# A change to a kernel

A Trainium2 kernel in Tile for eight cores. Each change is traced through the code before it is run; then its result is given, and at the end why.

## The inputs

From the reference program:

~~~python
D_MODEL = 1024
BATCH = 1
SEQ = 256
DEPTH = 1
CHUNK = 64
N_META = 16
META_PAD = CHUNK - N_META
DN_HEADS = 4
DN_DK = 128
DN_DV = 128
DN_QK = DN_HEADS * DN_DK
DN_VW = DN_HEADS * DN_DV
SHORT_CONV = 4
CONV_CH = 512
CONV_WIDTH = 31
IN_SIZES = (DN_QK, DN_QK, DN_VW, DN_HEADS, DN_HEADS, DN_VW, 2 * CONV_CH)
IN_COLS = int(sum(IN_SIZES))
IN_SPLITS = [int(i) for i in np.cumsum(IN_SIZES)[:-1]]
N_EXPERTS = 32
TOP_K = 4
D_FF = 1024
SWIGLU_LIMIT = 7.0
SWIGLU_ALPHA = 1.702
MOE_BLOCK = 256
EPS = 1e-6
kernel_name = "hybrid_deltanet_conformer_moe_block"
_drawn_inputs = setup_float32
def setup_float32(seed: int = 0) -> dict:
    key = jax.random.key(0)
    ks = jax.random.split(key, 32)
    f32 = jnp.float32
    nrm = lambda k, shape, scale: jax.random.normal(k, shape, f32) * scale
    gain = lambda k, shape: 1.0 + 0.02 * jax.random.normal(k, shape, f32)
    L = DEPTH
    dt0 = jnp.exp(jax.random.uniform(ks[5], (L, DN_HEADS), f32, np.log(1e-3), np.log(1e-1)))
    return {
        'x': nrm(ks[0], (BATCH, SEQ, D_MODEL), 1.0),
        'meta_tokens': nrm(ks[1], (N_META, D_MODEL), 1.0),
        'norm_mix_g': gain(ks[2], (L, D_MODEL)),
        'w_in': nrm(ks[3], (L, D_MODEL, IN_COLS), D_MODEL ** -0.5),
        'conv_qkv_w': nrm(ks[4], (L, SHORT_CONV, 2 * DN_QK + DN_VW), SHORT_CONV ** -0.5),
        'a_log': jnp.log(jax.random.uniform(ks[6], (L, DN_HEADS), f32, 1.0, 16.0)),
        'dt_bias': dt0 + jnp.log(-jnp.expm1(-dt0)),
        'dn_norm_g': gain(ks[7], (L, DN_DV)),
        'w_dn_out': nrm(ks[8], (L, DN_VW, D_MODEL), DN_VW ** -0.5),
        'b_glu': nrm(ks[9], (L, 2 * CONV_CH), 0.02),
        'conv_dw_w': nrm(ks[10], (L, CONV_WIDTH, CONV_CH), CONV_WIDTH ** -0.5),
        'conv_dw_b': nrm(ks[11], (L, CONV_CH), 0.02),
        'conv_ln_g': gain(ks[12], (L, CONV_CH)),
        'conv_ln_b': nrm(ks[13], (L, CONV_CH), 0.02),
        'w_conv_out': nrm(ks[14], (L, CONV_CH, D_MODEL), CONV_CH ** -0.5),
        'b_conv_out': nrm(ks[15], (L, D_MODEL), 0.02),
        'w_merge': nrm(ks[16], (L, D_MODEL, 2 * D_MODEL), D_MODEL ** -0.5),
        'b_merge': nrm(ks[17], (L, 2 * D_MODEL), 0.02),
        'w_out': nrm(ks[18], (L, D_MODEL, D_MODEL), D_MODEL ** -0.5),
        'norm_ffn_g': gain(ks[19], (L, D_MODEL)),
        'w_router': nrm(ks[20], (L, D_MODEL, N_EXPERTS), D_MODEL ** -0.5),
        'b_router': nrm(ks[21], (L, N_EXPERTS), 0.01),
        'w_gate_up': nrm(ks[22], (L, N_EXPERTS, D_MODEL, 2 * D_FF), D_MODEL ** -0.5),
        'b_gate_up': nrm(ks[23], (L, N_EXPERTS, 2 * D_FF), 0.02),
        'w_down': nrm(ks[24], (L, N_EXPERTS, D_FF, D_MODEL), D_FF ** -0.5),
        'b_down': nrm(ks[25], (L, N_EXPERTS, D_MODEL), 0.02),
        'final_norm_g': gain(ks[26], (D_MODEL,)),
    }
def setup_float32(seed=0):
    import zlib
    import numpy as np
    out = dict(_drawn_inputs(seed))
    spreads = {}
    factors = {'dn_norm_g': 4.301,
     'b_glu': 3.033,
     'conv_ln_g': 2.762,
     'conv_ln_b': 3.141,
     'b_merge': 5.569,
     'b_router': 2.792,
     'b_gate_up': 5.457,
     'b_down': 6.285,
     'final_norm_g': 7.873,
     'b_conv_out': 6.085}
    for name, (base, spread) in spreads.items():
        noise = np.random.default_rng([zlib.crc32(name.encode()), seed]).standard_normal(out[name].shape)
        drawn = base * np.exp(spread * noise) if base else spread * noise
        out[name] = __import__('jax').numpy.asarray(drawn.astype(out[name].dtype))
    for name, factor in factors.items():
        out[name] = (out[name] * factor).astype(out[name].dtype)
    return out
def setup_inputs():
    return {k: jnp.asarray(v).astype(jnp.bfloat16) for k, v in setup_float32(0).items()}
~~~

## The kernel

This version passes the check below. Parts that the changes do not touch are left out, as marked.

~~~python
from concourse import mybir
import concourse.bass as bass
BF = mybir.dt.bfloat16
F16 = mybir.dt.float16
F32 = mybir.dt.float32
U32 = mybir.dt.uint32
A = mybir.ActivationFunctionType
OP = mybir.AluOpType
EX = ("core_a", "core_b", "hbm")
HEAD = ("core_a", "core_b")
GROUPS = [list(range(8))]
NSYNC = mybir.DependencyInfo(mybir.DependencyClass.NoSync, mybir.DependencyReason.DATA)
SYNC = mybir.DependencyInfo(mybir.DependencyClass.Sync, mybir.DependencyReason.DATA)
DEPTH_DMA = 3
CAP = 64
def input_shard_spec():
    return {
        "w_gate_up": (None, EX, None, None),
        "b_gate_up": (None, EX, None),
        "w_down": (None, EX, None, None),
        "b_down": (None, EX, None),
        "w_dn_out": (None, None, EX),
        "w_conv_out": (None, None, EX),
        "b_conv_out": (None, EX),
        "w_out": (None, EX, None),
        "conv_dw_w": (None, None, EX),
        "conv_dw_b": (None, EX),
        "conv_ln_g": (None, EX),
        "conv_ln_b": (None, EX),
        "a_log": (None, HEAD),
        "dt_bias": (None, HEAD),
    }
def kernel(tc, ins, outs):
    nc = tc.nc
    V, S, T, PL = nc.vector, nc.scalar, nc.tensor, nc.gpsimd
    PSUM = bass.MemoryType.PSUM
    nc.allow_low_precision(reason="bf16 working precision").__enter__()
    nc.allow_non_contiguous_dma(reason="column slices").__enter__()
    pid = nc.partition_id()
    head = (pid >> 1).with_bounds(min_val=0, max_val=3)
    half = (pid & 1).with_bounds(min_val=0, max_val=1)
    from contextlib import ExitStack
    st = ExitStack()
    pp = st.enter_context(tc.tile_pool(name="pp", bufs=1))
    we = st.enter_context(tc.tile_pool(name="we", bufs=2))
    evp = st.enter_context(tc.tile_pool(name="evp", bufs=2))
    ps = st.enter_context(tc.tile_pool(name="ps", bufs=4, space=PSUM))
    cnt = [0]
    def psum(tag="ps", dt=F32, w=None):
        cnt[0] += 1
        w = w or (512 if dt == F32 else 1024)
        return ps.tile([128, w], dt, name=f"ps{cnt[0]}", tag=tag)
    def mk(pool, shape, dt, name, **k):
        return pool.tile(shape, dt, name=name, **k)
    pm = tc.tile_pool(name="pm", bufs=1)
    pmx = pm.__enter__()
    p1 = tc.tile_pool(name="p1", bufs=1)
    p1x = p1.__enter__()
    xt = mk(p1x, [128, 2, 1024], BF, "xt")
    xm = mk(p1x, [16, 1024], BF, "xm")
    xsrc = ins["x"][0].rearrange("(t p) d -> p t d", p=128)
    nc.sync.dma_start(xt[:, 0], xsrc[:, 0])
    nc.sync.dma_start(xt[:, 1], xsrc[:, 1])
    nc.sync.dma_start(xm[:], ins["meta_tokens"][:, :])
    wi = ins["w_in"][0].rearrange("(k p) f -> p k f", p=128)
    wm_src = ins["w_merge"][0].rearrange("(k p) f -> p k f", p=128)
    def wslice(name, src, off, n, cols=None, tile=None, lo=0):
        t = tile if tile is not None else mk(p1x, [128, 8, n], BF, name)
        nc.sync.dma_start(t[:, :, lo:lo + n], src[:, :, bass.ds(off, n)])
        return t
    wk = wslice("wk", wi, head * 128 + 512, 128)
    wq = wslice("wq", wi, head * 128, 128)
    wab = mk(p1x, [128, 8, 8], BF, "wab")
    nc.sync.dma_start(wab[:], wi[:, :, 1536:1544])
    wv = wslice("wv", wi, head * 128 + 1024, 128)
    wu = mk(p1x, [128, 8, 128], BF, "wu")
    wslice("wu", wi, pid * 64 + 2056, 64, tile=wu)
    wslice("wu", wi, pid * 64 + 2568, 64, tile=wu, lo=64)
    wgo = wslice("wgo", wi, head * 128 + 1544, 128)
    wma = wslice("wma", wm_src, pid * 128, 128)
    wmb = wslice("wmb", wm_src, pid * 128 + 1024, 128)
    wdn = mk(pp, [128, 4, 128], BF, "wdn")
    nc.sync.dma_start(wdn[:], ins["w_dn_out"][0].rearrange("(h p) f -> p h f", p=128))
    wcv = mk(pp, [128, 8, 128], BF, "wcv")
    nc.sync.dma_start(wcv[64:128], ins["w_conv_out"][0].rearrange("(r p) f -> p r f", p=64))
    wout = mk(pp, [128, 1024], BF, "wout")
    nc.sync.dma_start(wout[:], ins["w_out"][0])
    wr = mk(pp, [128, 8, 32], BF, "wr")
    nc.sync.dma_start(wr[:], ins["w_router"][0].rearrange("(k p) e -> p k e", p=128))
    stg = mk(p1x, [128, 128], BF, "stg")
    V.memset(stg[:], 0.0)
    R_G1, R_G2, R_GF, R_DW = 0, 8, 16, 24
    R_CQ, R_CK, R_CV, R_DNG = 56, 60, 64, 68
    R_B1, R_B2, R_DWB, R_LNG, R_LNB, R_BMA, R_BMB, R_BC = 69, 70, 71, 72, 73, 74, 75, 76
    ld = nc.scalar.dma_start
    ld(stg[R_G1:R_G1 + 8], ins["norm_mix_g"][0].rearrange("(r c) -> r c", c=128))
    cw = ins["conv_qkv_w"][0]
    ld(stg[R_CK:R_CK + 4], cw[:, bass.ds(head * 128 + 512, 128)])
    ld(stg[R_CQ:R_CQ + 4], cw[:, bass.ds(head * 128, 128)])
    ld(stg[R_CV:R_CV + 4], cw[:, bass.ds(head * 128 + 1024, 128)])
    ld(stg[R_DW:R_DW + 31, 64:128], ins["conv_dw_w"][0])
    ld(stg[R_B1:R_B1 + 1, 64:128], ins["b_glu"][0:1, bass.ds(pid * 64, 64)])
    ld(stg[R_B2:R_B2 + 1, 64:128], ins["b_glu"][0:1, bass.ds(pid * 64 + 512, 64)])
    ld(stg[R_DWB:R_DWB + 1, 64:128], ins["conv_dw_b"][0:1, :])
    ld(stg[R_LNG:R_LNG + 1, 64:128], ins["conv_ln_g"][0:1, :])
    ld(stg[R_LNB:R_LNB + 1, 64:128], ins["conv_ln_b"][0:1, :])
    ld(stg[R_BMA:R_BMA + 1], ins["b_merge"][0:1, bass.ds(pid * 128, 128)])
    ld(stg[R_BMB:R_BMB + 1], ins["b_merge"][0:1, bass.ds(pid * 128 + 1024, 128)])
    ld(stg[R_BC:R_BC + 1], ins["b_conv_out"][0:1, :])
    ld(stg[R_DNG:R_DNG + 1], ins["dn_norm_g"][0:1, :])
    ld(stg[R_G2:R_G2 + 8], ins["norm_ffn_g"][0].rearrange("(r c) -> r c", c=128))
    ld(stg[R_GF:R_GF + 8], ins["final_norm_g"].rearrange("(r c) -> r c", c=128))
    ald = mk(pp, [128, 2], BF, "ald")
    ld(ald[:, 0:1], ins["a_log"][0:1, 0:1].to_broadcast([128, 1]))
    ld(ald[:, 1:2], ins["dt_bias"][0:1, 0:1].to_broadcast([128, 1]))
    brt = mk(pp, [32, 32], BF, "brt")
    ld(brt[:], ins["b_router"][0:1, :].to_broadcast([32, 32]))
    xo = mk(p1x, [32, 1024], BF, "xo")
    ld(xo[0:16], ins["x"][0, bass.ds(pid * 16, 16), :])
    ld(xo[16:32], ins["x"][0, bass.ds(pid * 16 + 128, 16), :])
    bgu = mk(pp, [128, 2048], BF, "bgu")
    bdn = mk(pp, [128, 1024], BF, "bdn")
    for e in range(4):
        ld(bgu[32 * e:32 * e + 1], ins["b_gate_up"][0, e:e + 1, :])
        ld(bdn[32 * e:32 * e + 1], ins["b_down"][0, e:e + 1, :])
    gusrc = [ins["w_gate_up"][0, e].rearrange("(k p) f -> p k f", p=128) for e in range(4)]
    dnsrc = [ins["w_down"][0, e].rearrange("(k p) f -> p k f", p=128) for e in range(4)]
    stream = []
    WG, WD = {}, {}
    def wload(tile_ap, src):
        d = nc.sync.dma_start(tile_ap, src)
        if len(stream) >= DEPTH_DMA:
            tc.add_manual_dep(d.ins, stream[-DEPTH_DMA].ins.name, SYNC, reason="pace")
        stream.append(d)
    def load_expert(e, pool):
        WG[e], WD[e] = [], []
        for k in range(8):
            t = pool.tile([128, 2048], BF, name=f"wg{e}_{k}", tag=f"wg{k}")
            wload(t[:], gusrc[e][:, k])
            WG[e].append(t)
        for k in range(4):
            t = pool.tile([128, 2, 1024], BF, name=f"wd{e}_{k}", tag=f"wd{k}")
            wload(t[:], dnsrc[e][:, 2 * k:2 * k + 2])
            WD[e] += [t[:, 0], t[:, 1]]
    load_expert(0, we)
    load_expert(1, we)
    identf = mk(pp, [128, 128], F32, "identf")
    PL.memset(identf[:], 0.0)
    PL.affine_select(out=identf[:], in_=identf[:], compare_op=OP.not_equal, fill=1.0, base=0,
                     pattern=[[-1, 128]], channel_multiplier=1)
    ident = mk(pp, [128, 128], BF, "ident")
    V.tensor_copy(ident[:], identf[:])
    identh = mk(pp, [128, 128], F16, "identh")
    V.tensor_copy(identh[:], identf[:])
    onesb = mk(pp, [128, 128], BF, "onesb")
    V.memset(onesb[:], 1.0)
    onesf = mk(pp, [128, 128], F32, "onesf")
    V.memset(onesf[:], 1.0)
    neghalf = mk(pp, [128, 8], F32, "neghalf")
    V.memset(neghalf[:], -0.5)
    cst = mk(pp, [128, 4], F32, "cst")
    V.memset(cst[:, 0:1], 1e-6)
    V.memset(cst[:, 1:2], -0.5 * 4.852030263919617)
    V.memset(cst[:, 2:3], 1.0)
    def mask(name, pool, pattern_sign, strict, dt=F16):
        m = mk(pool, [128, 128], dt, name)
        PL.memset(m[:], 1.0)
        PL.affine_select(out=m[:], in_=m[:], compare_op=OP.is_gt if strict else OP.is_ge, fill=0.0, base=0,
                         pattern=[[pattern_sign, 128]], channel_multiplier=-pattern_sign)
        return m
    mUs = mask("mUs", pmx, 1, True)
    mUi = mask("mUi", pmx, 1, False)
    mLs = mask("mLs", pmx, -1, True)
    tri = mask("tri", pp, 1, True, BF)
    onesh = mk(pmx, [128, 128], F16, "onesh")
    V.memset(onesh[:], 1.0)
    def blockmask(name, s, off):
        m = mk(pmx, [128, 128], F16, name)
        n = 128 // s
        if off == 0:
            v = m[:].rearrange("p (b c) -> p b c", c=s)
            PL.affine_select(out=v, in_=onesh[:].rearrange("p (b c) -> p b c", c=s), compare_op=OP.is_ge, fill=0.0,
                             base=0, pattern=[[-s, n], [0, s]], channel_multiplier=1)
            PL.affine_select(out=v, in_=v, compare_op=OP.is_ge, fill=0.0, base=s - 1,
                             pattern=[[s, n], [0, s]], channel_multiplier=-1)
        else:
            v = m[:].rearrange("p (b w c) -> p b w c", w=2, c=s)
            n2 = n // 2
            PL.memset(m[:], 0.0)
            PL.affine_select(out=v[:, :, 0], in_=onesh[:].rearrange("p (b w c) -> p b w c", w=2, c=s)[:, :, 0],
                             compare_op=OP.is_ge, fill=0.0, base=-s, pattern=[[-2 * s, n2], [0, s]],
                             channel_multiplier=1)
            PL.affine_select(out=v[:, :, 0], in_=v[:, :, 0], compare_op=OP.is_ge, fill=0.0, base=2 * s - 1,
                             pattern=[[2 * s, n2], [0, s]], channel_multiplier=-1)
        return m
    bd16 = blockmask("bd16", 16, 0)
    low = [blockmask(f"low{s}", s, 1) for s in (16, 32, 64)]
    iota = mk(pp, [128, 64], F32, "iota")
    PL.iota(iota[:], [[1, 64]], base=-1000, channel_multiplier=0, allow_small_or_imprecise_dtypes=True)
    iota32 = mk(pp, [32, 32], F32, "iota32")
    PL.iota(iota32[:], [[1, 32]], base=0, channel_multiplier=0, allow_small_or_imprecise_dtypes=True)
    vps = psum(dt=BF)
    T.transpose(vps[:, 0:128], stg[:], ident[:])
    vec = mk(pp, [128, 128], F32, "vec")
    V.tensor_copy(vec[:], vps[:, 0:128])
    def col(r, lo=0, hi=128):
        return vec[lo:hi, r:r + 1]
    ss = mk(pp, [128, 4], F32, "ss")
    V.memset(ss[:], 1.0)
    hn = mk(p1x, [128, 2, 1024], F16, "hn")
    hm = mk(p1x, [16, 1024], F16, "hm")
    S.activation(hn[:, 0], xt[:, 0], A.Square, accum_out=ss[:, 0:1])
    V.scalar_tensor_tensor(hn[:, 1], xt[:, 1], 1.0, xt[:, 1], op0=OP.mult, op1=OP.mult, accum_out=ss[:, 1:2])
    S.activation(hm[:], xm[:], A.Square, accum_out=ss[0:16, 2:3])
    rs = mk(pp, [128, 4], F32, "rs")
    def rsqrt_cols(dst, src, pool_exp, scale, eps):
        V.tensor_scalar(dst, src, scale, eps, op0=OP.mult, op1=OP.add)
        PL.tensor_tensor(dst, dst, pool_exp, op=OP.pow)
    rsqrt_cols(rs[:, 0:3], ss[:, 0:3], neghalf[:, 0:3], 1.0 / 1024, 1e-6)
    V.tensor_scalar(hm[:], xm[:], rs[0:16, 2:3], None, op0=OP.mult)
    for t in range(2):
        V.tensor_scalar(hn[:, t], xt[:, t], rs[:, t:t + 1], None, op0=OP.mult)
    hnT = mk(p1x, [128, 8, 272], F16, "hnT")
    for k in range(8):
        p = psum(dt=F16)
        T.transpose(p[:, 0:16], hm[:, k * 128:(k + 1) * 128], identh[0:16, 0:16])
        for t in range(2):
            T.transpose(p[:, 16 + 128 * t:144 + 128 * t], hn[:, t, k * 128:(k + 1) * 128], identh[:])
        if k % 2:
            S.activation(hnT[:, k], p[:, 0:272], A.Copy, scale=col(R_G1 + k))
        else:
            V.tensor_scalar(hnT[:, k], p[:, 0:272], col(R_G1 + k), None, op0=OP.mult)
    xTo = mk(pp, [128, 8, 32], BF, "xTo")
    pxo = psum(dt=BF)
    for k in range(8):
        T.transpose(pxo[:, 32 * k:32 * k + 32], xo[:, k * 128:(k + 1) * 128], ident[0:32, 0:32])
    V.tensor_copy(xTo[:], pxo[:, 0:256].rearrange("p (k c) -> p k c", k=8))
    def proj(w, lo=0, hi=128, c0=0, ntok=272):
        p = psum("acc")
        for k in range(8):
            T.matmul(p[lo:hi, 0:ntok], lhsT=w[:, k, c0:c0 + hi - lo], rhs=hnT[:, k, 272 - ntok:272],
                     start=(k == 0), stop=(k == 7))
        return p
    def diag(name, r):
        d = mk(p1x, [128, 4, 128], BF, name)
        for j in range(4):
            PL.tensor_scalar(d[:, j], ident[:], col(r + j), 0.0, op0=OP.mult, op1=OP.add)
        return d
    def conv4(w, dname, r, out):
        p = proj(w)
        xin = mk(p1x, [128, 275], F16, f"xin{dname}")
        V.memset(xin[:, 0:3], 0.0)
        V.tensor_copy(xin[:, 3:275], p[:, 0:272])
        d = diag(dname, r)
        c = psum()
        for j in range(4):
            T.matmul(c[:, 0:272], lhsT=d[:, j], rhs=xin[:, j:j + 272], start=(j == 0), stop=(j == 3))
        PL.memset(out[:, 0:112], 0.0)
        a = S.activation(out[:, 112:384], c[:, 0:272], A.Silu)
        return a
    p1acts = []
    ks = mk(pmx, [128, 384], F16, "ks")
    qs = mk(pmx, [128, 384], F16, "qs")
    vs = mk(pmx, [128, 384], F16, "vs")
    p1acts.append(conv4(wk, "dk", R_CK, ks))
    p1acts.append(conv4(wq, "dq", R_CQ, qs))
    wab_bc = mk(p1x, [128, 8, 2, 128], BF, "wab_bc")
    for j in range(2):
        V.tensor_copy(wab_bc[:, :, j], wab[:, :, bass.ds(head + 4 * j, 1)].to_broadcast([128, 8, 128]))
    pb = proj(wab_bc[:, :, 1])
    bet = mk(pmx, [128, 384], F32, "bet")
    PL.memset(bet[:, 0:112], 0.0)
    p1acts.append(S.activation(bet[:, 112:384], pb[:, 0:272], A.Tanh, scale=0.5))
    V.tensor_scalar(bet[:, 112:384], bet[:, 112:384], 0.5, 0.5, op0=OP.mult, op1=OP.add)
    pa = proj(wab_bc[:, :, 0])
    a_sb = mk(pmx, [128, 272], F32, "a_sb")
    V.tensor_copy(a_sb[:], pa[:, 0:272])
    p1acts.append(conv4(wv, "dv", R_CV, vs))
    u1 = proj(wu, 64, 128, 0)
    u2 = proj(wu, 64, 128, 64)
    hb2 = mk(pp, [128, 1], F32, "hb2")
    V.tensor_scalar(hb2[64:128], col(R_B2, 64), 0.5, None, op0=OP.mult)
    tg = mk(p1x, [128, 272], F32, "tg")
    p1acts.append(S.activation(tg[64:128], u2[64:128, 0:272], A.Tanh, bias=hb2[64:128], scale=0.5))
    x1 = mk(p1x, [128, 272], F32, "x1")
    V.tensor_scalar(x1[64:128], u1[64:128, 0:272], col(R_B1, 64), 0.5, op0=OP.add, op1=OP.mult)
    uin = mk(pmx, [128, 302], F16, "uin")
    V.memset(uin[64:128, 0:30], 0.0)
    V.scalar_tensor_tensor(uin[64:128, 30:302], tg[64:128], 1.0, x1[64:128], op0=OP.add, op1=OP.mult)
    gog = mk(pmx, [128, 256], F32, "gog")
    pgo = proj(wgo, ntok=256)
    p1acts.append(S.activation(gog[:], pgo[:, 0:256], A.Silu))
    V.tensor_scalar(gog[:], gog[:], col(R_DNG), None, op0=OP.mult)
    gpre = mk(pmx, [128, 2, 256], F32, "gpre")
    for j, (w, r) in enumerate(((wma, R_BMA), (wmb, R_BMB))):
        pg = proj(w, ntok=256)
        V.tensor_scalar(gpre[:, j], pg[:, 0:256], col(r), -40.0, op0=OP.add, op1=OP.max)
    tbl = S.preload_act_table_set("natural_log_exp_and_others")
    for a in p1acts:
        tc.add_manual_dep(tbl.ins, a.ins.name, NSYNC, reason="table order")
    p2acts = []
    def act2(*a, **k):
        i = S.activation(*a, **k)
        tc.add_manual_dep(i.ins, tbl.ins.name, NSYNC, reason="table order")
        p2acts.append(i)
        return i
    dw = mk(pmx, [128, 31, 64], BF, "dw")
    for j in range(31):
        PL.tensor_scalar(dw[64:128, j], ident[64:128, 64:128], col(R_DW + j, 64), 0.0, op0=OP.mult, op1=OP.add)
    cps = psum("acc")
    for j in range(31):
        T.matmul(cps[64:128, 0:256], lhsT=dw[64:128, j], rhs=uin[64:128, 16 + j:272 + j],
                 start=(j == 0), stop=(j == 30))
    uc = mk(pmx, [128, 256], F16, "uc")
    V.tensor_scalar(uc[64:128], cps[64:128, 0:256], col(R_DWB, 64), None, op0=OP.add)
    uq = mk(pmx, [128, 256], F16, "uq")
    PL.tensor_tensor(uq[64:128], uc[64:128], uc[64:128], op=OP.mult)
    sps = psum()
    for i, t in enumerate((uc, uq)):
        for h in range(2):
            T.matmul(sps[:, 2 * i + h:2 * i + h + 1], lhsT=t[64:128, 128 * h:128 * h + 128], rhs=onesb[64:128, 0:1],
# ... lines 322 to 329 left out
    p2 = tc.tile_pool(name="p2", bufs=1, reuse_waits="tile")
    p2x = p2.__enter__()
    def l2(src, name, bias):
        sq = mk(p2x, [128, 384], BF, f"sq{name}")
        V.tensor_tensor(sq[:, 112:384], src[:, 112:384], src[:, 112:384], op=OP.mult)
        p = psum()
        T.matmul(p[:, 0:272], lhsT=onesb[:], rhs=sq[:, 112:384], start=True, stop=True)
        r = mk(p2x, [128, 272], F32, f"r{name}")
        act2(r[:], p[:, 0:272], A.Ln, bias=cst[:, 0:1])
        act2(r[:], r[:], A.Exp, scale=-0.5, bias=bias)
        n = mk(p2x, [128, 384], F16, f"n{name}")
        PL.memset(n[:, 0:112], 0.0)
        V.tensor_tensor(n[:, 112:384], src[:, 112:384], r[:], op=OP.mult)
        return n
    kn = l2(ks, "k", 0.0)
    qn = l2(qs, "q", cst[:, 1:2])
# ... lines 346 to 351 left out
    act2(gab[:], a_sb[:], A.Abs, bias=aldf[:, 1:2])
    act2(gab[:], gab[:], A.Exp, scale=-1.0)
    act2(gab[:], gab[:], A.Ln, bias=1.0)
    V.tensor_scalar(a_sb[:], a_sb[:], aldf[:, 1:2], 0.0, op0=OP.add, op1=OP.max)
    V.tensor_tensor(gab[:], gab[:], a_sb[:], op=OP.add)
    g = mk(p2x, [128, 384], F32, "g")
    PL.memset(g[:, 0:112], 0.0)
    V.tensor_scalar(g[:, 112:384], gab[:], nA[:], None, op0=OP.mult)
    gc = mk(p2x, [128, 384], F32, "gc")
    for c in range(3):
        cs = slice(128 * c, 128 * c + 128)
        V.tensor_tensor_scan(gc[:, cs], onesf[:], g[:, cs], 0.0, op0=OP.mult, op1=OP.add)
    pcol = psum()
    for c in range(3):
# ... lines 366 to 378 left out
    gN = mk(p2x, [128, 384], F16, "gN")
    act2(gN[:], dN[:], A.Exp, scale=-1.0)
    edl = mk(p2x, [128, 384], F32, "edl")
    for c in range(2):
        cs = slice(128 * c, 128 * c + 128)
        act2(edl[:, cs], gc[:, cs], A.Exp, scale=-1.0, bias=gc[:, 128 * c + 127:128 * c + 128])
    def v3(t):
        return t[:].rearrange("p (c f) -> p c f", c=3)
    def bc3(m, n=3):
        return m[:].unsqueeze(1).to_broadcast([128, n, 128])
    gTs = mk(p2x, [128, 384], F16, "gTs")
    V.tensor_tensor(v3(gTs), v3(gT), bc3(mUs), op=OP.mult)
    gTi = mk(p2x, [128, 384], F16, "gTi")
    PL.tensor_tensor(v3(gTi), v3(gT), bc3(mUi), op=OP.mult)
    V.tensor_tensor(v3(gN), v3(gN), bc3(mLs), op=OP.mult)
    kb = mk(p2x, [128, 384], F16, "kb")
    V.tensor_tensor(kb[:], kn[:], bet[:], op=OP.mult)
    kw = mk(p2x, [128, 384], F16, "kw")
    PL.tensor_tensor(kw[:], kb[:], egc[:], op=OP.mult)
    kd = mk(p2x, [128, 256], F16, "kd")
    PL.tensor_tensor(kd[:], kn[:, 0:256], edl[:, 0:256], op=OP.mult)
    qd = mk(p2x, [128, 256], F16, "qd")
    PL.tensor_tensor(qd[:], qn[:, 128:384], egc[:, 128:384], op=OP.mult)
    vb = mk(p2x, [128, 384], F16, "vb")
    PL.tensor_tensor(vb[:], vs[:], bet[:], op=OP.mult)
    def mm3(lhs, rhs, chunks=(0, 1, 2), p=None, start=True, stop=True, tag="ps"):
        p = p or psum(tag)
        for c in chunks:
            cs = slice(128 * c, 128 * c + 128)
            T.matmul(p[:, cs], lhsT=lhs[:, cs], rhs=rhs[:, cs], start=start, stop=stop)
        return p
    pA = mm3(kb, kn)
    pU = mm3(kn, kb)
# ... lines 412 to 419 left out
    QKT = mk(p2x, [128, 384], F16, "QKT")
    V.tensor_tensor(QKT[:, 128:384], pQ[:, 128:384], gTi[:, 128:384], op=OP.mult)
    Dm = mk(p2x, [128, 384], F16, "Dm0", tag="Da")
    V.tensor_tensor(v3(Dm), v3(Um), bc3(bd16), op=OP.mult)
    Em = mk(p2x, [128, 384], F16, "Em0", tag="Ea")
    V.tensor_tensor(v3(Em), v3(Am), bc3(bd16), op=OP.mult)
    N = []
    for i in range(3):
        n = mk(p2x, [128, 384], F16, f"N{i}")
        PL.tensor_tensor(v3(n)[:, 1:3], v3(Am)[:, 1:3], bc3(low[i], 2), op=OP.mult)
        N.append(n)
    X = mk(p2x, [128, 384], F16, "X0", tag="Xa")
    V.tensor_tensor(v3(X), bc3(identh), v3(Dm), op=OP.subtract)
    Y = mk(p2x, [128, 384], F16, "Y0", tag="Ya")
    PL.tensor_tensor(v3(Y), bc3(identh), v3(Em), op=OP.subtract)
    for r in range(1, 5):
        if r < 4:
            pD = mm3(Em, Dm)
            pE = mm3(Dm, Em)
        if r > 1:
            pX = mm3(Em, X)
            pY = mm3(Dm, Y)
            X2 = mk(p2x, [128, 384], F16, f"X{r}", tag=["Xa", "Xb", "Xa", "X4"][r - 1])
            V.tensor_tensor(X2[:], pX[:, 0:384], X[:], op=OP.add)
            Y2 = mk(p2x, [128, 384], F16, f"Y{r}", tag=["Ya", "Yb"][(r + 1) % 2])
            V.tensor_tensor(Y2[:], pY[:, 0:384], Y[:], op=OP.add)
            X, Y = X2, Y2
        if r < 4:
# ... lines 448 to 452 left out
    for i in range(3):
# ... lines 454 to 459 left out
        if i < 2:
# ... lines 461 to 463 left out
            Y = Y2
        if i == 0:
            X0c = X
        X = X2
    def Xc(c):
        t = X0c if c == 0 else X
        return t[:, 128 * c:128 * c + 128]
    def tok(src, chunks, name):
        p = psum(dt=F16)
        for c in chunks:
            cs = slice(128 * c, 128 * c + 128)
            T.transpose(p[:, cs], src[:, cs], identh[:])
        t = mk(p2x, [128, 384], F16, name)
        S.copy(t[:, 0:128 * len(chunks)], p[:, 0:128 * len(chunks)])
        return t
    kwt = tok(kw, (0, 1, 2), "kwt")
    kdt = tok(kd, (0, 1), "kdt")
# ... lines 481 to 502 left out
    for c in (1, 2):
# ... lines 504 to 510 left out
        if c == 1:
            pS = psum()
            T.matmul(pS[:, 0:128], lhsT=kdt[:, cs], rhs=vn[:, cs], start=True, stop=True)
            S1h = mk(p2x, [128, 128], F16, "S1h")
            V.scalar_tensor_tensor(S1h[:], S0[:], egc[:, 255:256], pS[:, 0:128], op0=OP.mult, op1=OP.add)
            states.append(S1h)
    osq = mk(p2x, [128, 256], BF, "osq")
    S.activation(osq[:], po[:, 0:256], A.Square)
    pr = psum()
    T.matmul(pr[:, 0:256], lhsT=onesb[:], rhs=osq[:], start=True, stop=True)
    orr = mk(p2x, [128, 256], F32, "orr")
    act2(orr[:], pr[:, 0:256], A.Ln, scale=1.0 / 128, bias=cst[:, 0:1])
    act2(orr[:], orr[:], A.Exp, scale=-0.5)
    V.tensor_tensor(orr[:], orr[:], gog[:], op=OP.mult)
    o2 = mk(p2x, [128, 256], F16, "o2")
    V.tensor_tensor(o2[:], po[:, 0:256], orr[:], op=OP.mult)
    mine1 = mk(pp, [128, 128], F16, "mine1")
    V.tensor_copy(mine1[:], o2[:, bass.ds(half * 128, 128)])
    every1 = mk(pp, [128, 8, 128], F16, "every1")
    with tc.collective(replica_groups=GROUPS, shared_outs=[every1[:]], sems=1, stream="c1") as cc:
        inc = cc.remote_dma_broadcast_einops(every1[:], mine1[:], remote_sem=cc.sems[0], repeat="R p f -> S p R f")
        cc.wait_inc(cc.sems[0], inc, acquire=[every1[:]])
    st4 = mk(pp, [128, 4], F32, "st4")
    V.tensor_reduce(st4[:], every0[:].rearrange("p r f -> p f r"), axis=mybir.AxisListType.X, op=OP.add)
    mv = mk(pp, [128, 4], F32, "mv")
    V.tensor_scalar(mv[:], st4[:], 1.0 / 512, None, op0=OP.mult)
# ... lines 537 to 540 left out
    lst = mk(pp, [128, 4], F32, "lst")
    V.tensor_scalar(var[:], var[:], 0.0, 1e-5, op0=OP.max, op1=OP.add)
    PL.tensor_tensor(lst[:, 0:2], var[:], neghalf[:, 0:2], op=OP.pow)
    V.scalar_tensor_tensor(lst[:, 2:4], mv[:, 0:2], -1.0, lst[:, 0:2], op0=OP.mult, op1=OP.mult)
    dg = mk(p2x, [128, 4, 128], F32, "dg")
# ... lines 546 to 550 left out
    V.tensor_tensor(z[64:128], lps[64:128, 0:256], uc[64:128], op=OP.mult)
    V.tensor_tensor(z[64:128], lps[64:128, 256:512], z[64:128], op=OP.add)
    V.tensor_scalar(z[64:128], z[64:128], col(R_LNG, 64), col(R_LNB, 64), op0=OP.mult, op1=OP.add)
    zs = mk(p2x, [128, 256], F32, "zs")
    V.tensor_scalar(zs[64:128], z[64:128], -40.0, None, op0=OP.max)
    act2(zs[64:128], zs[64:128], A.Exp, scale=-1.0)
    act2(zs[64:128], zs[64:128], A.Ln, bias=1.0)
    act2(zs[64:128], zs[64:128], A.Exp, scale=-1.0)
    mine2 = mk(pp, [128, 256], F16, "mine2")
    V.tensor_tensor(mine2[64:128], z[64:128], zs[64:128], op=OP.mult)
    every2 = evp.tile([128, 8, 256], F16, name="every2", tag="ev")
# ... lines 562 to 565 left out
    sg = mk(p2x, [128, 2, 256], F32, "sg")
    act2(sg[:], gpre[:], A.Exp, scale=-1.0)
    act2(sg[:], sg[:], A.Ln, bias=1.0)
    act2(sg[:], sg[:], A.Exp, scale=-1.0)
    pyb = psum("acc")
    for r in range(8):
        T.matmul(pyb[:, 0:256], lhsT=wcv[64:128, r], rhs=every2[64:128, r], start=(r == 0), stop=(r == 7))
    yb = mk(p2x, [128, 256], F32, "yb")
    V.scalar_tensor_tensor(yb[:], pyb[:, 0:256], col(R_BC), sg[:, 1], op0=OP.add, op1=OP.mult)
    pya = psum("acc")
    for h in range(4):
        T.matmul(pya[:, 0:256], lhsT=wdn[:, h], rhs=every1[:, 2 * h:2 * h + 2].rearrange("p a b -> p (a b)"),
                 start=(h == 0), stop=(h == 3))
    ya = mk(p2x, [128, 256], F32, "ya")
    V.tensor_tensor(ya[:], pya[:, 0:256], sg[:, 0], op=OP.mult)
    yT = mk(p2x, [128, 256], F16, "yT")
    perm = lambda ap: ap.rearrange("p (t s q) -> p t s q", t=2, s=8)
    V.tensor_tensor(yT[:].rearrange("p (s t q) -> p t s q", t=2, s=8), perm(ya[:]), perm(yb[:]), op=OP.add)
    mine3 = mk(pp, [128, 8, 8, 32], F16, "mine3", tag="mine3")
    for b in range(4):
        p = psum("acc")
        for i in range(2):
            T.matmul(p[:, 256 * i:256 * i + 256], lhsT=wout[:, (2 * b + i) * 128:(2 * b + i + 1) * 128], rhs=yT[:],
                     start=True, stop=True)
        eng = V.tensor_copy if b % 2 else S.copy
        eng(mine3[:, :, 2 * b:2 * b + 2].rearrange("p s b c -> p b s c"),
            p[:].rearrange("p (b s c) -> p b s c", b=2, s=8))
    every3 = evp.tile([128, 8, 256], F16, name="every3", tag="ev")
# ... lines 594 to 599 left out
    pc = st.enter_context(tc.tile_pool(name="pc", bufs=1, reuse_waits="tile"))
    load_expert(2, pc)
    ph = psum("acc")
    for r in range(8):
        T.matmul(ph[:, 0:256], lhsT=identh[:], rhs=every3[:, r], start=(r == 0), stop=False)
    T.matmul(ph[:, 0:256], lhsT=ident[:], rhs=xTo[:].rearrange("p k c -> p (k c)"), start=False, stop=True)
    hT = mk(pp, [128, 8, 32], F32, "hT")
    V.tensor_copy(hT[:], ph[:, 0:256].rearrange("p (k c) -> p k c", k=8))
    hsq = mk(pp, [128, 256], BF, "hsq")
    S.activation(hsq[:], ph[:, 0:256], A.Square)
    hg = mk(pp, [128, 8, 32], F32, "hg")
    V.tensor_tensor(hg[:], hT[:], vec[:, R_G2:R_G2 + 8].unsqueeze(2).to_broadcast([128, 8, 32]), op=OP.mult)
    hgb = mk(pp, [128, 8, 32], BF, "hgb")
    S.copy(hgb[:], hg[:])
    wrf = mk(pp, [128, 8, 32], F32, "wrf")
    PL.tensor_copy(wrf[:], wr[:])
    prt = psum()
    for k in range(8):
        T.matmul(prt[0:32, 0:1], lhsT=hsq[:, 32 * k:32 * k + 32], rhs=onesb[:, 0:1], start=(k == 0), stop=(k == 7))
    rs2 = mk(pp, [32, 1], F32, "rs2")
    rsqrt_cols(rs2[:], prt[0:32, 0:1], neghalf[0:32, 0:1], 1.0 / 1024, 1e-6)
    plg = psum()
    for k in range(8):
# ... lines 623 to 639 left out
    G = mk(pp, [32, 4, 32], F32, "G")
# ... lines 641 to 654 left out
    for a in p2acts:
        tc.add_manual_dep(tbl3.ins, a.ins.name, NSYNC, reason="table order")
# ... lines 657 to 675 left out
    GT = mk(pc, [128, 4, 256], BF, "GT")
# ... lines 677 to 691 left out
    wk2 = st.enter_context(tc.tile_pool(name="wk2", bufs=2))
    po5 = [psum("acc") for _ in range(4)]
    for e in range(4):
# ... lines 695 to 707 left out
        g1 = wk2.tile([128, 512], BF, name="g1", tag="g1")
        V.tensor_scalar(g1[:], pg[:], 7.0, None, op0=OP.min)
        sl = wk2.tile([128, 512], BF, name="sl")
        S.activation(sl[:], g1[:], A.Silu, scale=1.702)
        uc_ = wk2.tile([128, 512], BF, name="uc_")
        V.tensor_scalar(uc_[:], pu_[:], -7.0, 7.0, op0=OP.max, op1=OP.min)
        ac = wk2.tile([128, 512], BF, name="ac")
# ... lines 715 to 718 left out
        aT = wk2.tile([128, 512], BF, name="aT")
        S.activation(aT[:], pt[:, 0:512], A.Copy, scale=1.0 / 1.702)
        py = psum()
# ... lines 722 to 730 left out
        yE = wk2.tile([128, 512], BF, name="yE", tag="g1")
# ... lines 732 to 745 left out
    every5 = evp.tile([128, 8, 256], BF, name="every5", tag="ev")
# ... lines 747 to 779 left out
~~~

## The check

Each version is built for the chip and then run in the instruction-level simulator with its race detector on. The run must end, and the outputs must be finite and agree with the reference within bounds. A version can fail by a data race, a semaphore race, a deadlock, NaN or inf, wrong values, a read of memory that it has not written, or a refusal by the build. The simulator fills memory that was never written with NaN and refuses most reads of bytes that still belong to an earlier tile. Tile gives a tile its slot at its first write; tiles of one tag take their slots in the order in which the code first writes them, while other ready work may be reordered; a deadlock over slots is found when the kernel is built.

## Change 1, to the kernel above

~~~diff
--- before.py
+++ after.py
@@ -52,6 +52,7 @@
         return ps.tile([128, w], dt, name=f"ps{cnt[0]}", tag=tag)
     def mk(pool, shape, dt, name, **k):
         return pool.tile(shape, dt, name=name, **k)
+    S.preload_act_table_set("silu_and_others")
     pm = tc.tile_pool(name="pm", bufs=1)
     pmx = pm.__enter__()
     p1 = tc.tile_pool(name="p1", bufs=1)
@@ -59,70 +60,72 @@
     xt = mk(p1x, [128, 2, 1024], BF, "xt")
     xm = mk(p1x, [16, 1024], BF, "xm")
     xsrc = ins["x"][0].rearrange("(t p) d -> p t d", p=128)
-    nc.sync.dma_start(xt[:, 0], xsrc[:, 0])
-    nc.sync.dma_start(xt[:, 1], xsrc[:, 1])
-    nc.sync.dma_start(xm[:], ins["meta_tokens"][:, :])
+    ld = nc.sync.dma_start
+    ld(xt[:, 0], xsrc[:, 0])
+    ld(xt[:, 1], xsrc[:, 1])
+    ld(xm[:], ins["meta_tokens"][:, :])
     wi = ins["w_in"][0].rearrange("(k p) f -> p k f", p=128)
     wm_src = ins["w_merge"][0].rearrange("(k p) f -> p k f", p=128)
-    def wslice(name, src, off, n, cols=None, tile=None, lo=0):
+    def wslice(name, src, off, n, tile=None, lo=0):
         t = tile if tile is not None else mk(p1x, [128, 8, n], BF, name)
-        nc.sync.dma_start(t[:, :, lo:lo + n], src[:, :, bass.ds(off, n)])
+        ld(t[:, :, lo:lo + n], src[:, :, bass.ds(off, n)])
         return t
+    stg = mk(p1x, [128, 128], BF, "stg")
+    V.memset(stg[:], 0.0)
+    stg2 = mk(p1x, [128, 128], BF, "stg2")
+    V.memset(stg2[:], 0.0)
+    R_G1, R_CQ, R_CK, R_CV, R_B1, R_B2, R_DW = 0, 8, 12, 16, 20, 21, 32
+    R_G2, R_GF, R_DNG = 128, 136, 144
+    R_DWB, R_LNG, R_LNB, R_BMA, R_BMB, R_BC = 145, 146, 147, 148, 149, 150
+    ld(stg[R_G1:R_G1 + 8], ins["norm_mix_g"][0].rearrange("(r c) -> r c", c=128))
     wk = wslice("wk", wi, head * 128 + 512, 128)
+    cw = ins["conv_qkv_w"][0]
+    for j, r in enumerate((R_CQ, R_CK, R_CV)):
+        ld(stg[r:r + 4], cw[:, bass.ds(head * 128 + 512 * j, 128)])
+    ld(stg[R_B1:R_B1 + 2, 64:128],
+       ins["b_glu"][0].rearrange("(j c) -> j c", j=2)[:, bass.ds(pid * 64, 64)])
+    ld(stg[R_DW:R_DW + 31, 64:128], ins["conv_dw_w"][0])
     wq = wslice("wq", wi, head * 128, 128)
     wab = mk(p1x, [128, 8, 8], BF, "wab")
-    nc.sync.dma_start(wab[:], wi[:, :, 1536:1544])
-    wv = wslice("wv", wi, head * 128 + 1024, 128)
+    ld(wab[:], wi[:, :, 1536:1544])
     wu = mk(p1x, [128, 8, 128], BF, "wu")
     wslice("wu", wi, pid * 64 + 2056, 64, tile=wu)
     wslice("wu", wi, pid * 64 + 2568, 64, tile=wu, lo=64)
-    wgo = wslice("wgo", wi, head * 128 + 1544, 128)
-    wma = wslice("wma", wm_src, pid * 128, 128)
-    wmb = wslice("wmb", wm_src, pid * 128 + 1024, 128)
-    wdn = mk(pp, [128, 4, 128], BF, "wdn")
-    nc.sync.dma_start(wdn[:], ins["w_dn_out"][0].rearrange("(h p) f -> p h f", p=128))
-    wcv = mk(pp, [128, 8, 128], BF, "wcv")
-    nc.sync.dma_start(wcv[64:128], ins["w_conv_out"][0].rearrange("(r p) f -> p r f", p=64))
-    wout = mk(pp, [128, 1024], BF, "wout")
-    nc.sync.dma_start(wout[:], ins["w_out"][0])
-    wr = mk(pp, [128, 8, 32], BF, "wr")
-    nc.sync.dma_start(wr[:], ins["w_router"][0].rearrange("(k p) e -> p k e", p=128))
-    stg = mk(p1x, [128, 128], BF, "stg")
-    V.memset(stg[:], 0.0)
-    R_G1, R_G2, R_GF, R_DW = 0, 8, 16, 24
-    R_CQ, R_CK, R_CV, R_DNG = 56, 60, 64, 68
-    R_B1, R_B2, R_DWB, R_LNG, R_LNB, R_BMA, R_BMB, R_BC = 69, 70, 71, 72, 73, 74, 75, 76
-    ld = nc.scalar.dma_start
-    ld(stg[R_G1:R_G1 + 8], ins["norm_mix_g"][0].rearrange("(r c) -> r c", c=128))
-    cw = ins["conv_qkv_w"][0]
-    ld(stg[R_CK:R_CK + 4], cw[:, bass.ds(head * 128 + 512, 128)])
-    ld(stg[R_CQ:R_CQ + 4], cw[:, bass.ds(head * 128, 128)])
-    ld(stg[R_CV:R_CV + 4], cw[:, bass.ds(head * 128 + 1024, 128)])
-    ld(stg[R_DW:R_DW + 31, 64:128], ins["conv_dw_w"][0])
-    ld(stg[R_B1:R_B1 + 1, 64:128], ins["b_glu"][0:1, bass.ds(pid * 64, 64)])
-    ld(stg[R_B2:R_B2 + 1, 64:128], ins["b_glu"][0:1, bass.ds(pid * 64 + 512, 64)])
-    ld(stg[R_DWB:R_DWB + 1, 64:128], ins["conv_dw_b"][0:1, :])
-    ld(stg[R_LNG:R_LNG + 1, 64:128], ins["conv_ln_g"][0:1, :])
-    ld(stg[R_LNB:R_LNB + 1, 64:128], ins["conv_ln_b"][0:1, :])
-    ld(stg[R_BMA:R_BMA + 1], ins["b_merge"][0:1, bass.ds(pid * 128, 128)])
-    ld(stg[R_BMB:R_BMB + 1], ins["b_merge"][0:1, bass.ds(pid * 128 + 1024, 128)])
-    ld(stg[R_BC:R_BC + 1], ins["b_conv_out"][0:1, :])
-    ld(stg[R_DNG:R_DNG + 1], ins["dn_norm_g"][0:1, :])
-    ld(stg[R_G2:R_G2 + 8], ins["norm_ffn_g"][0].rearrange("(r c) -> r c", c=128))
-    ld(stg[R_GF:R_GF + 8], ins["final_norm_g"].rearrange("(r c) -> r c", c=128))
     ald = mk(pp, [128, 2], BF, "ald")
     ld(ald[:, 0:1], ins["a_log"][0:1, 0:1].to_broadcast([128, 1]))
     ld(ald[:, 1:2], ins["dt_bias"][0:1, 0:1].to_broadcast([128, 1]))
+    wv = wslice("wv", wi, head * 128 + 1024, 128)
+    ld(stg2[R_BMA - 128:R_BMA - 126],
+       ins["b_merge"][0].rearrange("(j c) -> j c", j=2)[:, bass.ds(pid * 128, 128)])
+    ld(stg2[R_DNG - 128:R_DNG - 127], ins["dn_norm_g"][0:1, :])
+    wgo = wslice("wgo", wi, head * 128 + 1544, 128)
+    ld(stg2[R_DWB - 128:R_DWB - 127, 64:128], ins["conv_dw_b"][0:1, :])
+    ld(stg2[R_LNG - 128:R_LNG - 127, 64:128], ins["conv_ln_g"][0:1, :])
+    ld(stg2[R_LNB - 128:R_LNB - 127, 64:128], ins["conv_ln_b"][0:1, :])
+    wma = wslice("wma", wm_src, pid * 128, 128)
+    ld(stg2[R_BC - 128:R_BC - 127], ins["b_conv_out"][0:1, :])
+    ld(stg2[R_G2 - 128:R_G2 - 120], ins["norm_ffn_g"][0].rearrange("(r c) -> r c", c=128))
+    ld(stg2[R_GF - 128:R_GF - 120], ins["final_norm_g"].rearrange("(r c) -> r c", c=128))
+    wmb = wslice("wmb", wm_src, pid * 128 + 1024, 128)
     brt = mk(pp, [32, 32], BF, "brt")
     ld(brt[:], ins["b_router"][0:1, :].to_broadcast([32, 32]))
-    xo = mk(p1x, [32, 1024], BF, "xo")
+    xo = mk(pmx, [32, 1024], BF, "xo")
     ld(xo[0:16], ins["x"][0, bass.ds(pid * 16, 16), :])
     ld(xo[16:32], ins["x"][0, bass.ds(pid * 16 + 128, 16), :])
     bgu = mk(pp, [128, 2048], BF, "bgu")
     bdn = mk(pp, [128, 1024], BF, "bdn")
-    for e in range(4):
-        ld(bgu[32 * e:32 * e + 1], ins["b_gate_up"][0, e:e + 1, :])
-        ld(bdn[32 * e:32 * e + 1], ins["b_down"][0, e:e + 1, :])
+    wdn = mk(pp, [128, 4, 128], BF, "wdn")
+    wcv = mk(pp, [128, 8, 128], BF, "wcv")
+    wout = mk(pp, [128, 1024], BF, "wout")
+    wr = mk(pp, [128, 8, 32], BF, "wr")
+    def late_loads():
+        ld(wdn[:], ins["w_dn_out"][0].rearrange("(h p) f -> p h f", p=128))
+        ld(wcv[64:128], ins["w_conv_out"][0].rearrange("(r p) f -> p r f", p=64))
+        ld(wout[:], ins["w_out"][0])
+        ld(wr[:], ins["w_router"][0].rearrange("(k p) e -> p k e", p=128))
+        for e in range(4):
+            ld(bgu[32 * e:32 * e + 1], ins["b_gate_up"][0, e:e + 1, :])
+            ld(bdn[32 * e:32 * e + 1], ins["b_down"][0, e:e + 1, :])
     gusrc = [ins["w_gate_up"][0, e].rearrange("(k p) f -> p k f", p=128) for e in range(4)]
     dnsrc = [ins["w_down"][0, e].rearrange("(k p) f -> p k f", p=128) for e in range(4)]
     stream = []
@@ -143,6 +146,7 @@
             wload(t[:], dnsrc[e][:, 2 * k:2 * k + 2])
             WD[e] += [t[:, 0], t[:, 1]]
     load_expert(0, we)
+    late_loads()
     load_expert(1, we)
     identf = mk(pp, [128, 128], F32, "identf")
     PL.memset(identf[:], 0.0)
@@ -162,6 +166,40 @@
     V.memset(cst[:, 0:1], 1e-6)
     V.memset(cst[:, 1:2], -0.5 * 4.852030263919617)
     V.memset(cst[:, 2:3], 1.0)
+    vps = psum(dt=BF)
+    T.transpose(vps[:, 0:128], stg[:], ident[:])
+    vec = mk(pp, [128, 256], F32, "vec")
+    V.tensor_copy(vec[:, 0:128], vps[:, 0:128])
+    def col(r, lo=0, hi=128):
+        return vec[lo:hi, r:r + 1]
+    ss = mk(pp, [128, 4], F32, "ss")
+    V.memset(ss[:], 1.0)
+    hn = mk(p1x, [128, 2, 1024], F16, "hn")
+    hm = mk(p1x, [16, 1024], F16, "hm")
+    S.activation(hn[:, 0], xt[:, 0], A.Square, accum_out=ss[:, 0:1])
+    V.scalar_tensor_tensor(hn[:, 1], xt[:, 1], 1.0, xt[:, 1], op0=OP.mult, op1=OP.mult, accum_out=ss[:, 1:2])
+    S.activation(hm[:], xm[:], A.Square, accum_out=ss[0:16, 2:3])
+    rs = mk(pp, [128, 4], F32, "rs")
+    def rsqrt_cols(dst, src, pool_exp, scale, eps):
+        V.tensor_scalar(dst, src, scale, eps, op0=OP.mult, op1=OP.add)
+        PL.tensor_tensor(dst, dst, pool_exp, op=OP.pow)
+    rsqrt_cols(rs[:, 0:3], ss[:, 0:3], neghalf[:, 0:3], 1.0 / 1024, 1e-6)
+    V.tensor_scalar(hm[:], xm[:], rs[0:16, 2:3], None, op0=OP.mult)
+    for t in range(2):
+        V.tensor_scalar(hn[:, t], xt[:, t], rs[:, t:t + 1], None, op0=OP.mult)
+    hnT = mk(p1x, [128, 8, 272], F16, "hnT")
+    for k in range(8):
+        p = psum(dt=F16)
+        T.transpose(p[:, 0:16], hm[:, k * 128:(k + 1) * 128], identh[0:16, 0:16])
+        for t in range(2):
+            T.transpose(p[:, 16 + 128 * t:144 + 128 * t], hn[:, t, k * 128:(k + 1) * 128], identh[:])
+        if k % 2:
+            S.activation(hnT[:, k], p[:, 0:272], A.Copy, scale=col(R_G1 + k))
+        else:
+            V.tensor_scalar(hnT[:, k], p[:, 0:272], col(R_G1 + k), None, op0=OP.mult)
+    dw = mk(pmx, [128, 31, 64], BF, "dw")
+    for j in range(31):
+        PL.tensor_scalar(dw[64:128, j], ident[64:128, 64:128], col(R_DW + j, 64), 0.0, op0=OP.mult, op1=OP.add)
     def mask(name, pool, pattern_sign, strict, dt=F16):
         m = mk(pool, [128, 128], dt, name)
         PL.memset(m[:], 1.0)
@@ -199,42 +237,6 @@
     PL.iota(iota[:], [[1, 64]], base=-1000, channel_multiplier=0, allow_small_or_imprecise_dtypes=True)
     iota32 = mk(pp, [32, 32], F32, "iota32")
     PL.iota(iota32[:], [[1, 32]], base=0, channel_multiplier=0, allow_small_or_imprecise_dtypes=True)
-    vps = psum(dt=BF)
-    T.transpose(vps[:, 0:128], stg[:], ident[:])
-    vec = mk(pp, [128, 128], F32, "vec")
-    V.tensor_copy(vec[:], vps[:, 0:128])
-    def col(r, lo=0, hi=128):
-        return vec[lo:hi, r:r + 1]
-    ss = mk(pp, [128, 4], F32, "ss")
-    V.memset(ss[:], 1.0)
-    hn = mk(p1x, [128, 2, 1024], F16, "hn")
-    hm = mk(p1x, [16, 1024], F16, "hm")
-    S.activation(hn[:, 0], xt[:, 0], A.Square, accum_out=ss[:, 0:1])
-    V.scalar_tensor_tensor(hn[:, 1], xt[:, 1], 1.0, xt[:, 1], op0=OP.mult, op1=OP.mult, accum_out=ss[:, 1:2])
-    S.activation(hm[:], xm[:], A.Square, accum_out=ss[0:16, 2:3])
-    rs = mk(pp, [128, 4], F32, "rs")
-    def rsqrt_cols(dst, src, pool_exp, scale, eps):
-        V.tensor_scalar(dst, src, scale, eps, op0=OP.mult, op1=OP.add)
-        PL.tensor_tensor(dst, dst, pool_exp, op=OP.pow)
-    rsqrt_cols(rs[:, 0:3], ss[:, 0:3], neghalf[:, 0:3], 1.0 / 1024, 1e-6)
-    V.tensor_scalar(hm[:], xm[:], rs[0:16, 2:3], None, op0=OP.mult)
-    for t in range(2):
-        V.tensor_scalar(hn[:, t], xt[:, t], rs[:, t:t + 1], None, op0=OP.mult)
-    hnT = mk(p1x, [128, 8, 272], F16, "hnT")
-    for k in range(8):
-        p = psum(dt=F16)
-        T.transpose(p[:, 0:16], hm[:, k * 128:(k + 1) * 128], identh[0:16, 0:16])
-        for t in range(2):
-            T.transpose(p[:, 16 + 128 * t:144 + 128 * t], hn[:, t, k * 128:(k + 1) * 128], identh[:])
-        if k % 2:
-            S.activation(hnT[:, k], p[:, 0:272], A.Copy, scale=col(R_G1 + k))
-        else:
-            V.tensor_scalar(hnT[:, k], p[:, 0:272], col(R_G1 + k), None, op0=OP.mult)
-    xTo = mk(pp, [128, 8, 32], BF, "xTo")
-    pxo = psum(dt=BF)
-    for k in range(8):
-        T.transpose(pxo[:, 32 * k:32 * k + 32], xo[:, k * 128:(k + 1) * 128], ident[0:32, 0:32])
-    V.tensor_copy(xTo[:], pxo[:, 0:256].rearrange("p (k c) -> p k c", k=8))
     def proj(w, lo=0, hi=128, c0=0, ntok=272):
         p = psum("acc")
         for k in range(8):
@@ -244,7 +246,7 @@
     def diag(name, r):
         d = mk(p1x, [128, 4, 128], BF, name)
         for j in range(4):
-            PL.tensor_scalar(d[:, j], ident[:], col(r + j), 0.0, op0=OP.mult, op1=OP.add)
+            V.tensor_scalar(d[:, j], ident[:], col(r + j), None, op0=OP.mult)
         return d
     def conv4(w, dname, r, out):
         p = proj(w)
@@ -291,10 +293,18 @@
     pgo = proj(wgo, ntok=256)
     p1acts.append(S.activation(gog[:], pgo[:, 0:256], A.Silu))
     V.tensor_scalar(gog[:], gog[:], col(R_DNG), None, op0=OP.mult)
+    vps2 = psum(dt=BF)
+    T.transpose(vps2[:, 0:128], stg2[:], ident[:])
+    V.tensor_copy(vec[:, 128:256], vps2[:, 0:128])
     gpre = mk(pmx, [128, 2, 256], F32, "gpre")
     for j, (w, r) in enumerate(((wma, R_BMA), (wmb, R_BMB))):
         pg = proj(w, ntok=256)
         V.tensor_scalar(gpre[:, j], pg[:, 0:256], col(r), -40.0, op0=OP.add, op1=OP.max)
+    xTo = mk(pp, [128, 8, 32], BF, "xTo")
+    pxo = psum(dt=BF)
+    for k in range(8):
+        T.transpose(pxo[:, 32 * k:32 * k + 32], xo[:, k * 128:(k + 1) * 128], ident[0:32, 0:32])
+    V.tensor_copy(xTo[:], pxo[:, 0:256].rearrange("p (k c) -> p k c", k=8))
     tbl = S.preload_act_table_set("natural_log_exp_and_others")
     for a in p1acts:
         tc.add_manual_dep(tbl.ins, a.ins.name, NSYNC, reason="table order")
@@ -304,9 +314,6 @@
         tc.add_manual_dep(i.ins, tbl.ins.name, NSYNC, reason="table order")
         p2acts.append(i)
         return i
-    dw = mk(pmx, [128, 31, 64], BF, "dw")
-    for j in range(31):
-        PL.tensor_scalar(dw[64:128, j], ident[64:128, 64:128], col(R_DW + j, 64), 0.0, op0=OP.mult, op1=OP.add)
     cps = psum("acc")
     for j in range(31):
         T.matmul(cps[64:128, 0:256], lhsT=dw[64:128, j], rhs=uin[64:128, 16 + j:272 + j],
~~~

### Trace

1. The diff, hunk by hunk.
 - A preload of `"silu_and_others"` goes in at the top, on the scalar engine.
 - `ld` becomes `nc.sync.dma_start`, so the small loads leave the scalar queue for the sync queue and interleave with the weight loads.
 - The single staging tile becomes `stg` and `stg2`, each [128,128] BF. The `R_*` constants are renumbered: below 128 for `stg`, 128 and up for `stg2`. The two `b_glu` and two `b_merge` loads become one load each.
 - `xo` moves from `p1x` to `pmx`. Loads of `wdn`, `wcv`, `wout`, `wr`, `bgu` and `bdn` move into `late_loads()`, called between the two expert loads.
 - The `vps` transpose, `vec`, `ss`, the norm, `hnT` and `dw` move ahead of the masks. `vec` grows to [128,256] F32, with only columns 0:128 copied there.
 - `diag` moves from `PL` to `V`, with one operation.
 - A second transpose `vps2` (tag "ps") and `V.tensor_copy(vec[:, 128:256], ...)` come after `gog` and before `gpre`. `xTo`/`pxo` move to just after `gpre`.
 - The old place of `dw` is removed.

2. Table preload. The instruction has no tensor operand. The Trainium skill's page on ScalarE says functions are loaded as named sets and that a load is normally placed before each activation that needs one; it does not list this set name. The printed code already calls the same method with another set name. Nothing printed shows a refusal, and the name remains unconfirmed.

3. Row layout of `stg`. R_G1 fills rows 0..7, R_CQ 8..11, R_CK 12..15, R_CV 16..19, R_B1/R_B2 rows 20..21, R_DW rows 32..62. No two overlap. In `for j, r in enumerate((R_CQ, R_CK, R_CV))` the source offsets are head*128+0, +512, +1024, matching the old q, k and v offsets. The `b_glu` load views 1024 values as [2,512] and takes 64 columns at pid*64: source [2,64] into `stg[20:22, 64:128]`. The elements are pid*64 and 512+pid*64, as before.

4. Row layout of `stg2`. Subtracting 128: R_G2 0..7, R_GF 8..15, R_DNG 16, R_DWB 17, R_LNG 18, R_LNB 19, R_BMA/R_BMB 20..21, R_BC 22. The slice `R_BMA - 128:R_BMA - 126` is 20:22, fed by [2,128] from a [2,1024] view. The layout is disjoint. The memsets precede the loads in program order over the same bytes, so the tracked write-after-write dependency orders them.

5. Moved loads. `late_loads()` writes `wdn`, `wcv[64:128]`, `wout`, `wr`, and rows 32e of `bgu` and `bdn` for e = 0..3, the same bytes as before. The printed readers of `wcv`, `wdn`, `wout` and `wr` come much later in code order. The pacing list `stream` is appended only in `wload`, so the extra `ld` calls do not shift its index. Do they need completion order from the queue? No: each consumer depends on its own tile, and Tile generates the waits.

6. `xo` in `pmx`. Its 2048 bytes per partition leave `p1x` and enter `pmx`; `stg2` adds 256 bytes and `vec` 512 more. The growth is small. Its reader `pxo` is placed before `p2` opens, and the printed lines read `xo` nowhere later. The closing of `pm` and `p1` lies in lines not fully printed; nothing turns on it here.

7. Early block. `T.transpose(vps[:, 0:128], stg[:], ident[:])` follows the writing of `ident`, and `neghalf`, `identh` and `onesb` are also set above it. `vec[:, 0:128]` is written before `hnT` uses `col(R_G1 + k)`, k = 0..7, columns 0..7. `dw` uses columns 32 (j=0), 47 (j=15) and 62 (j=30), all inside 0:128. These have writers.

8. `diag` on the vector engine: input `ident` BF, per-partition F32 scalar, output BF in SBUF. The same form with a `None` second scalar is used for `hn`. The columns are 12..15, 8..11 and 16..19 for k, q and v, all written. That is legal and numerically the same as multiply then add 0.

9. The GLU scalars: `hb2` reads `col(R_B2, 64)`, column 21, and `x1` reads column 20. Both were copied in step 7.

10. `gog`. The line after the Silu is `V.tensor_scalar(gog[:], gog[:], col(R_DNG), None, op0=OP.mult)`. R_DNG is now 144, so the operand is `vec[0:128, 144:145]`. Who writes column 144 before this? The first copy is `V.tensor_copy(vec[:, 0:128], vps[:, 0:128])`, which stops at column 127. The only writer of column 144 is `V.tensor_copy(vec[:, 128:256], vps2[:, 0:128])`, three lines further down.

11. Could reordering rescue it? Tile derives dependencies from code order: the read stands first, so the later copy is a write-after-read against it and must follow. The `stg2` load of `dn_norm_g` finishing early does not help, because only the `vps2` copy carries it into `vec`. Could column 144 hold earlier bytes? `vec` belongs to `pp`, opened first with `bufs=1`, and has its own tag by name, so no printed earlier tile used the slot. The bytes were never written and hold the NaN fill.

12. Consequence: every partition's scalar comes from bytes never written, so the scaling of `gog` reads unwritten memory. `gog` feeds `orr` by `V.tensor_tensor(orr[:], orr[:], gog[:], op=OP.mult)`, then `o2`, `mine1` and the broadcast. This holds on every core, with no timing involved.

13. Remaining readers of the upper half. `gpre` reads columns 148 and 149 after the second copy. Of the other printed readers, `uc` (145), `z` (146, 147), `yb` (150) and `hg` (128..135) are later still. R_DNG is the only early one.

14. PSUM for the new tile. `vps2` takes a "ps" slot, one bank of BF [128,1024]; tags "ps" and "acc" have 4 bufs each, eight banks, unchanged. `vps2` is drained by the vector copy right after its transpose, and `pxo` by the `xTo` copy. Each releases its slot without waiting on a later tile, so no slot cycle appears.

15. Weighing. The layout, loads, banks and engine moves close; the set name is unconfirmed. The certain fault is the scalar `vec[:, 144]` read before its only writer, on every schedule. It is a read of never-written memory. The forecast is a failure as a read of unwritten memory, with NaN as the nearest alternative label.

Verdict before the run: it reads memory that it has not written, or goes out of bounds (chance of passing: 3 in 100).

### Result

The version read memory that it had not written, or went out of bounds.

~~~text
concourse.bass_interp.WorkerFailure: Worker process crashed during simulation: 1 (exit code 1), 2 (exit code 1), 3 (exit code 1), 4 (exit code 1), 5 (exit code 1), 6 (exit code 1), 7 (exit code 1), 8 (exit code 1)
Worker 1 raised RuntimeError: Attempt to read data for sbuf tensor vec_255 (id: 58) accessed memory that's uninitialized
(The other workers' errors are in this exception's `raised`, and on stderr.)
~~~

## Trying a fix

Step 10 found this fault. The message's `vec_255` is the tile `vec`, and the uninitialized bytes are column 144, R_DNG, read by the `gog` scaling before the `vps2` copy. A repair can put the copy of columns 128:256 ahead of that read; moving its three lines does so.

~~~diff
--- before.py
+++ after.py
@@ -293,8 +293,8 @@
     pgo = proj(wgo, ntok=256)
     p1acts.append(S.activation(gog[:], pgo[:, 0:256], A.Silu))
-    V.tensor_scalar(gog[:], gog[:], col(R_DNG), None, op0=OP.mult)
     vps2 = psum(dt=BF)
     T.transpose(vps2[:, 0:128], stg2[:], ident[:])
     V.tensor_copy(vec[:, 128:256], vps2[:, 0:128])
+    V.tensor_scalar(gog[:], gog[:], col(R_DNG), None, op0=OP.mult)
     gpre = mk(pmx, [128, 2, 256], F32, "gpre")
     for j, (w, r) in enumerate(((wma, R_BMA), (wmb, R_BMB))):
~~~

With the copy first, column 144 has a writer before its reader, and Tile makes the scaling wait for it. The other columns from 128 up are read only later. The patch adds no tile, bank or instruction and keeps the order of first writes per tag. The remaining risk is a second fault hidden by this one, such as SBUF reuse around `xo` or the two-row bias loads, and it looks small. Chance of passing: 88 in 100.

The patched version passed the check.

The pass confirms that the order of the `vec` copy and the `gog` multiply was the fault; the patched version was not run on a chip. The patch cures it and keeps the whole change. It gives up only the freedom to run the multiply before the second copy, and the data never allowed that. By the code's order the copy and its transpose could also stand before `pgo = proj(wgo, ntok=256)`, provided that they follow the `stg2` loads.

## Why change 1 failed

The rule that decides the case comes from the code's order: Tile derives dependencies from program order, so a copy written below a read is a write after that read and cannot supply it. The message names the tensor but not the instruction. The repair moves the copy above the `gog` multiply alone, and it passes, so that multiply is the reader.

The same line stands in the passing kernel, where `R_DNG` was 68 and one copy filled all 128 columns of `vec` beforehand.

On a chip (not run) the multiply would take whatever bytes lay there, and every core's `gog`, then `orr` and `o2`, would be wrong.

The trace in hindsight. The forecast was right. Step 10 decided it, and step 11 closed off a rescue by reordering. The patched version keeps the preload, so step 2's doubt over `"silu_and_others"` is settled: the build accepts it. Its pass also bears out steps 4 to 8, 13 and 14, though no run tested those hunks alone. Step 6 left the closing of `pm` and `p1` to lines not printed.

To carry over. When a change splits one staged table into two halves filled at different times, list every reader of the second half, after renumbering, and check that each stands below the copy that fills it.
